# A change to a kernel

A Trainium2 kernel in raw Bass. Each change is traced through the code before it is run; then its result is given, and at the end why.

## The inputs

From the reference program:

~~~python
D_MODEL = 1024
BATCH = 1
SEQ = 2048
DEPTH = 1
DEC_BATCH = 8
DEC_SEQ = 16
PAST_LEN = 1024
CHUNK = 64
WINDOW = 128
WINDOW_CHUNKS = WINDOW // CHUNK
HEAD_DIM = 64
N_Q_HEADS = 8
N_KV_HEADS = 2
GROUP = N_Q_HEADS // N_KV_HEADS
ATTN_WIDTH = N_Q_HEADS * HEAD_DIM
KV_WIDTH = N_KV_HEADS * HEAD_DIM
CONV_CH = 512
CONV_K = 31
FFN_K = 3
D_FF = 2816
N_BUCKETS = 32
MAX_DISTANCE = 128
RMS_EPS = 1e-6
LN_EPS = 1e-5
NEG = -1e30
IN_SIZES = (ATTN_WIDTH, KV_WIDTH, KV_WIDTH, CONV_CH, CONV_CH, D_MODEL, D_MODEL)
IN_WIDTH = sum(IN_SIZES)
IN_SPLITS = tuple(int(s) for s in np.cumsum(IN_SIZES)[:-1])
kernel_name = "hybrid_swa_conformer_convffn_stream_step"
_drawn_inputs = setup_inputs
def setup_inputs(seed: int = 0) -> dict:
    key = jax.random.key(seed)
    ks = iter(jax.random.split(key, 40))
    f32 = jnp.float32
    def nrm(shape, scale):
        return jax.random.normal(next(ks), shape, f32) * scale
    def gain(shape):
        return 1.0 + nrm(shape, 0.05)
    L = DEPTH
    return {
        "x_prompt": nrm((BATCH, SEQ, D_MODEL), 1.0),
        "x_sample": nrm((DEC_BATCH, DEC_SEQ, D_MODEL), 1.0),
        "cache_k": nrm((L, DEC_BATCH, WINDOW, N_KV_HEADS, HEAD_DIM), 1.0),
        "cache_v": nrm((L, DEC_BATCH, WINDOW, N_KV_HEADS, HEAD_DIM), 1.0),
        "cache_conv": nrm((L, DEC_BATCH, CONV_K - 1, CONV_CH), 0.5),
        "cache_ffn": nrm((L, DEC_BATCH, FFN_K - 1, D_FF), 1.0),
        "c_prompt": nrm((BATCH, D_MODEL), 1.0),
        "c_sample": nrm((DEC_BATCH, D_MODEL), 1.0),
        "rel_table": nrm((N_BUCKETS, N_Q_HEADS), 0.5),
        "w_ada": nrm((L, D_MODEL, 6 * D_MODEL), 0.5 * D_MODEL ** -0.5),
        "b_ada": nrm((L, 6 * D_MODEL), 0.02),
        "g_pre_mix": gain((L, D_MODEL)),
        "g_post_mix": gain((L, D_MODEL)),
        "g_pre_ffn": gain((L, D_MODEL)),
        "g_post_ffn": gain((L, D_MODEL)),
        "w_in": nrm((L, D_MODEL, IN_WIDTH), D_MODEL ** -0.5),
        "sinks": nrm((L, N_Q_HEADS), 1.0),
        "w_o_attn": nrm((L, ATTN_WIDTH, D_MODEL), ATTN_WIDTH ** -0.5),
        "conv_w": nrm((L, CONV_K, CONV_CH), CONV_K ** -0.5),
        "conv_b": nrm((L, CONV_CH), 0.02),
        "ln_g": gain((L, CONV_CH)),
        "ln_b": nrm((L, CONV_CH), 0.02),
        "w_pw": nrm((L, CONV_CH, D_MODEL), CONV_CH ** -0.5),
        "w_out": nrm((L, D_MODEL, D_MODEL), D_MODEL ** -0.5),
        "w_gate": nrm((L, D_MODEL, D_FF), D_MODEL ** -0.5),
        "w_up": nrm((L, D_MODEL, D_FF), D_MODEL ** -0.5),
        "ffn_conv_w": nrm((L, FFN_K, D_FF), FFN_K ** -0.5),
        "ffn_conv_b": nrm((L, D_FF), 0.02),
        "w_down": nrm((L, D_FF, D_MODEL), D_FF ** -0.5),
    }
def setup_inputs(seed=0):
    import zlib
    import numpy as np
    out = dict(_drawn_inputs(seed))
    spreads = {}
    factors = {'g_post_mix': 3.793,
     'g_post_ffn': 4.095,
     'sinks': 8.0,
     'conv_b': 5.339,
     'ln_g': 3.453,
     'ln_b': 8.0,
     'ffn_conv_b': 8.0}
    for name, (base, spread) in spreads.items():
        noise = np.random.default_rng([zlib.crc32(name.encode()), seed]).standard_normal(out[name].shape)
        drawn = base * np.exp(spread * noise) if base else spread * noise
        out[name] = __import__('jax').numpy.asarray(drawn.astype(out[name].dtype))
    for name, factor in factors.items():
        out[name] = (out[name] * factor).astype(out[name].dtype)
    return out
~~~

## The kernel

This version passes the check below. Parts that the changes do not touch are left out, as marked.

~~~python
from contextlib import ExitStack, contextmanager
import numpy as np
import concourse.bass as bass
from concourse import mybir
ALU = mybir.AluOpType
ACT = mybir.ActivationFunctionType
AX = mybir.AxisListType
F32 = mybir.dt.float32
F16 = mybir.dt.float16
P = 128
D = 1024
KD = D // P
CHUNK = 64
HD = 64
CT = 4
TAPS = 31
FT = 22
FTAPS = 3
STREAMS = 8
SQ = 16
SKEYS = CHUNK + SQ
NVEC = 1 + STREAMS
# ... lines 23 to 25 left out
WSCALE = 64.0
UNSCALE = 1.0 / WSCALE
PROMPT = (704, 704, 640)
SAMPLE = (0, 0, STREAMS * SQ)
BLOCK = (352, 352, 384)
GROUPS = 3
T = 768
# ... lines 33 to 36 left out
U_IN, U_MIX, U_OUT, U_UP, U_DOWN, UNITS = 0, 30, 38, 46, 90, 106
KMAX = 11
T_IN, T_MIX, T_OUT, T_UP, T_DOWN, TILES = 0, 30, 46, 54, 98, 106
S_IN, S_MIX, S_OUT, S_UP, S_DOWN, STEPS = 0, 30, 46, 54, 98, 114
# ... lines 41 to 51 left out
SUM = events("pre", "mean", "var", "post", "ffn", "end")
# ... lines 53 to 55 left out
def steps_done(g, step, b=1):
    return 2 * (g * STEPS + step) + b + 1
def read_done(g, tile, parity, b):
    return g * TILES + tile + b + 1 - parity
def pieces(g, b):
    lo, hi = b * BLOCK[g], (b + 1) * BLOCK[g]
    if SAMPLE[g] and b == 1:
        return [(lo, PROMPT[g] - lo, False), (PROMPT[g], SAMPLE[g], True)]
    return [(lo, hi - lo, False)]
def streaming_layer(nc, x, w8, w11, w_ada, b_ada, cond, gains, rel, onehot, headmask, identity, sinks, sinks_s,
# ... lines 66 to 68 left out
    with ExitStack() as ctx:
# ... lines 70 to 73 left out
        def sem(name):
            return ctx.enter_context(nc.semaphore(name))
        main = bank("main", [P, 4, 512])
        ps_score = bank("ps_score", [P, 2, 512])
        ps_av = bank("ps_av", [P, 512])
        ps_pt = bank("ps_pt", [P, 512])
# ... lines 80 to 82 left out
        shared = sb("shared", [P, 18432])
        gates = shared[:, 0:16 * T].rearrange("p (m t) -> p m t", m=16)
        q = shared[:, 16 * T:20 * T].rearrange("p (m t) -> p m t", m=4)
        att = shared[:, 20 * T:24 * T].bitcast(F16).rearrange("p (s m t) -> p s m t", s=2, m=4)
# ... lines 87 to 90 left out
        dw = xres_words[:, 0:CT * T].rearrange("p (c t) -> p c t", c=CT)
# ... lines 92 to 101 left out
        yc = yc_words[:, :].bitcast(F16).rearrange("p (s c t) -> p s c t", s=2, c=CT)
# ... lines 103 to 106 left out
        kk = sb("kk", [P, CHUNK + T])
        vv = sb("vv", [P, CHUNK + T])
        glu = sb("glu", [P, CT, TAPS - 1 + 704])
        glu_s = sb("glu_s", [P, CT, STREAMS, TAPS - 1 + SQ])
        ks = sb("ks", [P, STREAMS, SKEYS])
        vw = sb("vw", [P, STREAMS, SKEYS])
# ... lines 113 to 115 left out
        newt, acc, acc_next = (small[:, n, :] for n in (0, 2, 4))
# ... lines 117 to 125 left out
        ident = sb("ident", [P, P])
        ones = sb("ones", [P, P])
        silu_c = sb("silu_c", [P, KD, NVEC])
# ... lines 129 to 143 left out
        cond_sb = shared[:, 0:KD * NVEC].rearrange("p (k n) -> p k n", k=KD)
        tanh_c = shared[:, 256:256 + KD * NVEC].rearrange("p (k n) -> p k n", k=KD)
# ... lines 146 to 151 stand in the diff
        first_in = sem("first_in")
        consts_in = sem("consts_in")
        x_in = [sem(f"x_in{b}") for b in range(2)]
        ada_in = [sem(f"ada_in{s}") for s in range(4)]
        w_in = [sem(f"w_in{s}") for s in range(2)]
        stored = sem("stored")
        w_hi = sem("w_hi")
        w_lo = sem("w_lo")
# ... lines 160 to 165 stand in the diff
        sq_ready = sem("sq_ready")
        out_sq = sem("out_sq")
# ... lines 168 to 171 left out
        ss_acc = sem("ss_acc")
        ss_mm = sem("ss_mm")
# ... lines 174 to 185 left out
        scores = sem("scores")
# ... lines 187 to 193 left out
        centred = sem("centred")
# ... lines 195 to 198 left out
        yc_ready = sem("yc_ready")
# ... lines 200 to 206 left out
        dve_own = sem("dve_own")
        dve_conv = sem("dve_conv")
        act_own = sem("act_own")
        block = ctx.enter_context(nc.Block())
        class Own:
# ... lines 212 to 218 left out
            def link(self, ins):
                self.mark(ins)
                self.wait()
            @contextmanager
            def loop(self, lo, hi, steps):
                at = self.n
                with self.eng.Fori(lo, hi) as i:
                    self.extra = (i - lo) * steps
                    yield i
                assert self.n - at == steps, (self.n - at, steps)
                self.extra = 0
                self.n = at + steps * (hi - lo)
        firsts = [(cond_sb, cond), (rel_sb, rel), (oh_sb, onehot), (ident[:, :], identity)]
        consts = [(gain_sb[:, :, :], gains), (bada_sb[:, :], b_ada), (mask_sb[:, :], headmask), (sink_sb[:, :], sinks),
                  (sink_s_sb[:, :], sinks_s), (convw_sb[:, :, :], conv_w), (convb_sb[:, :], conv_b),
                  (lng_sb[:, :], ln_g), (lnb_sb[:, :], ln_b), (fw_sb[:, :, :], fconv_w), (fb_sb[:, :], fconv_b),
                  (ks[:, :, 0:CHUNK], k_hist), (vw[:, :, 0:CHUNK], v_hist),
                  (ffn_hist_sb[:, :, :, :], ffn_hist)] + [
                  (glu_s[:, c, :, 0:TAPS - 1], conv_hist[:, c, :, :]) for c in range(CT)]
        CONSTS = 16 * len(consts)
# ... lines 239 to 245 stand in the diff
            sp.dma_start(y[:, :, START[g] + c0:START[g] + c1], xres[:, :, c0:c1]).then_inc(stored, 16)
        def apply_steps(g, index):
# ... lines 248 to 252 left out
        def paired(g, step, unit, b):
            return steps_done(g, step - 1) + 2 * b + unit + 1
# ... lines 255 to 257 left out
        def _(sp):
            for dst, src in firsts:
                sp.dma_start(dst, src).then_inc(first_in, 16)
            def load_x(g, b, again=False):
                c = slice(b * BLOCK[g], (b + 1) * BLOCK[g])
                src = x[:, :, START[g] + c.start:START[g] + c.stop]
                dst = xres[:, :, c] if again else scratch[b][:, :, 0:BLOCK[g]]
                sp.dma_start(dst, src).then_inc(x_in[b], 16)
# ... lines 266 to 270 left out
            for dst, src in consts:
                sp.dma_start(dst, src).then_inc(consts_in, 16)
            for n in range(ADA_PAIRS):
                if n >= 4:
                    sp.wait_ge(ada_mm, n - 3)
                sp.dma_start(ada_raw[:, 2 * (n % 4):2 * (n % 4) + 2, :, :],
                             w_ada[2 * n:2 * n + 2, :, :, :].rearrange("u p k n -> p u k n"))\
                  .then_inc(ada_in[n % 4], 16)
# ... lines 279 to 286 stand in the diff
                        sp.wait_ge(ada_mm, ADA_PAIRS + 4 * (i - LATE_PAIR - 1) + s + 1)
                    sp.dma_start(ada_late[s], w_ada[bass.ds(2 * KD + 4 * (i - LATE_PAIR) + s, 1), :, :, :]
                                 .rearrange("u p k n -> p (u k) n")).then_inc(ada_in[s], 16)
            for g in range(GROUPS):
                if g > 0:
                    for s in range(2):
                        sp.wait_ge(w_lo, g * UNITS + s - 1)
                        unit8(s, s)
                    sp.wait_ge(mm, 2 * g * STEPS)
# ... lines 296 to 299 left out
                def units8(lo, hi, late=False):
                    with sp.Fori(lo, hi) as i:
# ... lines 302 to 309 stand in the diff
                        sp.wait_ge(att_ready, ITEM0[g + 1])
                        for b in range(2):
# ... lines 312 to 318 stand in the diff
                        units8(lo, hi)
                for lo, hi in ((0, 2), (2, KD)):
                    if lo > 0 and g < GROUPS - 1:
                        sp.wait_ge(gelu_ready, 2 * (g + 1) * FT)
                        load_x(g + 1, 0)
                    with sp.Fori(lo, hi) as i:
                        for s in range(2):
                            sp.wait_ge(w_lo, g * UNITS + U_DOWN + 2 * i + s - 1)
# ... lines 327 to 329 left out
            for b in range(2):
                sp.wait_ge(y_ready, 2 * (GROUPS - 1) + b + 1)
# ... lines 332 to 357 left out
        def _(pe):
            def split_product(out, s, kw, nk, moving, k0, cols, start, stop, parts=None):
# ... lines 360 to 369 left out
            def column_sums(g, kind, b):
                B = BLOCK[g]
                pe.wait_ge(ss_acc, ACC[kind, g, b])
                pe.matmul(ps_score[:, b, 0:B], ones[:, :], acc[:, b * B:(b + 1) * B], start=True, stop=True)\
                  .then_inc(ss_mm, 1)
            def token_sums(g, kind, b):
                B, Q = BLOCK[g], BLOCK[g] // 4
# ... lines 377 to 386 left out
            def spread(g, kind, b):
                Q = BLOCK[g] // 4
# ... lines 389 to 393 left out
            def psum_free(g, tile, b, parity):
                if isinstance(tile, int) and g * TILES + tile < 2:
                    return
                pe.wait_ge(free[parity], read_done(g, tile - 2, parity, b))
            def plain(g, unit, tile, parity, b):
                pe.wait_ge(w_lo, g * UNITS + unit + 1)
                psum_free(g, tile, b, parity)
                cols = slice(b * BLOCK[g], (b + 1) * BLOCK[g])
                split_product(main[:, 2 * parity + b, 0:BLOCK[g]], parity, 0, KD, hm, 0, cols,
                              True, True).then_inc(mm, 1)
# ... lines 404 to 415 left out
            def item_transpose(g, n):
                pe.wait_ge(probs, ITEM0[g] + n + 1)
                for r in range(4):
                    ins = pe.transpose(ps_pt[:, P * r:P * r + P], prob[:, P * r:P * r + P], ident[:, :])
                ins.then_inc(pt_ready, 1)
            def item_output(g, n):
                pe.wait_ge(pt_copied, ITEM0[g] + n + 1)
                for j in range(2):
                    ins = pe.matmul(ps_av[64 * j:64 * j + 64, P:P + 256], vtok[:, 64 * j:64 * j + 64],
                                    pt[:, 256 * j:256 * j + 256], start=True, stop=True)
                ins.then_inc(av_ready, 1)
            def sample_scores(g, n):
                item = ITEM0[g] + n
# ... lines 429 to 436 left out
            def sample_transpose(g, n):
                pe.wait_ge(probs, ITEM0[g] + n + 1)
                for s in range(4):
                    ins = pe.transpose(ps_pt[0:SKEYS, P * s:P * s + P], prob[:, SKEYS * s:SKEYS * s + SKEYS],
                                       ident[:, :])
                ins.then_inc(pt_ready, 1)
            def sample_output(g, n):
# ... lines 444 to 463 left out
                token_sums(0, "pre", b)
                spread(0, "pre", b)
# ... lines 466 to 498 stand in the diff
                for unit in range(2):
                    plain(g, unit, unit, unit, 0)
                if g > 0:
                    token_sums(g, "pre", 1)
                    spread(g, "pre", 1)
# ... lines 504 to 543 stand in the diff
                                  w_out_parts[:, slot]).then_inc(mm, 1)
                pe.wait_ge(mg_lo, g * 2 * KD + 2 * KD - 1)
                for n in range(2):
                    pe.wait_ge(w_lo, g * UNITS + U_OUT + n + 1)
                    out_pass(0, n, n, w_out_slot(n), 0)
                with pe.Fori(1, 4) as i:
                    for s in range(2):
                        pe.wait_ge(w_lo, g * UNITS + U_OUT + 2 * i + s + 1)
# ... lines 552 to 598 left out
        def _(act):
            own = Own(act, act_own)
            def high(g, unit, s, nk, steps, n=None):
                act.wait_ge(w_in[s], 8 * (g * UNITS + unit - s) + 16)
                if steps is not None:
                    act.wait_ge(mm, steps)
                dst = whl[:, s, 0, 0:nk, :] if n is None else w_out_parts[:, w_out_slot(n), 0]
                act.activation(dst, raw[:, s, 0:nk, :], ACT.Copy, scale=WSCALE)
                act.activation(raw[:, s, 0:nk, :], raw[:, s, 0:nk, :], ACT.Copy, scale=WSCALE).then_inc(w_hi, 1)
            def tile_read(g, step, b):
                act.wait_ge(mm, steps_done(g, step, b))
            def blk(g, b):
                return slice(b * BLOCK[g], (b + 1) * BLOCK[g])
# ... lines 612 to 617 left out
            def high_of_h(g, b, index, steps):
                for k in steps:
                    act.wait_ge(xa_ready, apply_base(g, index) + k + 1)
                    c0, w, _ = pieces(g, b)[-1 if k == KD else 0]
                    at = c0 - b * BLOCK[g]
# ... lines 623 to 632 left out
            def stage_prompt(g, n):
                item = ITEM0[g] + n
# ... lines 635 to 639 left out
            def exp_item(g, n, width):
                act.wait_ge(shifted, ITEM0[g] + n + 1)
                act.activation(esink[:, :], esink[:, :], ACT.Exp)
                act.activation(prob[:, 0:width], prob[:, 0:width], ACT.Exp).then_inc(exped, 1)
            def copy_prompt(g, n):
                act.wait_ge(pt_ready, ITEM0[g] + n + 1)
                act.activation(vtok[:, 0:P], ps_av[:, 0:P], ACT.Copy)
                act.activation(pt, ps_pt[:, :], ACT.Copy).then_inc(pt_copied, 1)
            def stage_sample(g, n):
# ... lines 649 to 651 left out
                for j in range(2):
                    for m in range(4):
                        ins = act.activation(
                            qz[64 * j:64 * j + 64, :, :].rearrange("p s (t h) -> p s t h", h=8)[:, :, :, 4 * j + m],
                            q[64 * j:64 * j + 64, m, c0:c0 + 4 * SQ].rearrange("p (s t) -> p s t", s=4), ACT.Copy)
                ins.then_inc(staged, 1)
            def copy_sample(g, n):
                act.wait_ge(pt_ready, ITEM0[g] + n + 1)
# ... lines 660 to 669 stand in the diff
                tile_read(g, step, b)
# ... lines 671 to 697 stand in the diff
            for g in range(GROUPS):
                B = BLOCK[g]
                if g == 0:
                    for b in range(2):
                        act.wait_ge(x_in[b], 16)
                        square(scratch[b][:, :, 0:B], squares_first[b][:, :, 0:B])
# ... lines 704 to 709 stand in the diff
                    square(scratch[1][:, :, 0:B], squares_later[:, :, 0:B])
                    act.wait_ge(y_ready, 2 * g)
                    all_high_of_h(g, 0, 0)
# ... lines 713 to 761 stand in the diff
                for b in range(2):
                    sqrt_of(g, "var", b)
                for b in range(2):
                    act.wait_ge(ln_ready, 2 * g + b + 1)
                    for c in range(CT):
                        ins = act.activation(dw[:, c, blk(g, b)], dw[:, c, blk(g, b)], ACT.Identity,
                                             scale=lng_sb[:, c:c + 1], bias=lnb_sb[:, c:c + 1])
                    own.link(ins)
                    act.activation(q[:, :, blk(g, b)], dw[:, :, blk(g, b)], ACT.Tanh).then_inc(silu_ready, 1)
                for b in range(2):
                    act.wait_ge(swish_ready, 2 * g + b + 1)
                    act.activation(yc[:, 0, :, blk(g, b)], dw[:, :, blk(g, b)], ACT.Copy).then_inc(yc_hi, 1)
                def mix(m, s, last=False):
                    high(g, U_MIX + m + 1, 1 - s, KD, steps_done(g, S_MIX + 2 * m - 1), 0 if last else None)
                    for b in range(2):
                        act.wait_ge(mg_ready, 2 * (g * KD + m) + b + 1)
                        act.activation(hm[:, 0, bass.ds(m, 1), blk(g, b)].rearrange("p o t -> p (o t)"),
                                       small[:, 2, blk(g, b)], ACT.Copy, scale=0.5 * UNSCALE).then_inc(mg_hi, 1)
# ... lines 780 to 913 left out
        def _(dve):
            own = Own(dve, dve_own)
            def blk(g, b):
                return slice(b * BLOCK[g], (b + 1) * BLOCK[g])
# ... lines 918 to 956 left out
            def feature_sum(dst, src):
                return dve.tensor_reduce(dst, src.rearrange("p k t -> p t k"), AX.X, ALU.add)
            def reciprocal_root(g, kind, b, scale, eps):
                Q = BLOCK[g] // 4
# ... lines 961 to 976 left out
            def over_tiles(a, n):
                return a.unsqueeze(1).broadcast_to([P, n, a.shape[1]])
# ... lines 979 to 1072 left out
            def sample_logits(g, n):
                dve.wait_ge(scores, ITEM0[g] + n + 1)
                own.link(dve.tensor_tensor(prob[:, 0:4 * SKEYS].rearrange("p (s w) -> p s w", s=4),
                                           ps_score[:, 0, 0:4 * SKEYS].rearrange("p (s w) -> p s w", s=4),
                                           over_tiles(bias_s[:, :], 4), ALU.add))
                shift_rows(SKEYS, sink_s_sb[:, 0:1].broadcast_to([P, 4]))
# ... lines 1079 to 1088 left out
            def normalise(g, n, keys):
                dve.wait_ge(exped, ITEM0[g] + n + 1)
                own.link(dve.tensor_reduce(rowsum[:, :], rows(keys), AX.X, ALU.add))
                own.link(dve.tensor_tensor(rowsum[:, :], rowsum[:, :], esink[:, :], ALU.add))
                own.link(dve.reciprocal(rowsum[:, :], rowsum[:, :]))
                dve.tensor_tensor(rows(keys), rows(keys), over_keys(rowsum[:, :], keys), ALU.mult).then_inc(probs, 1)
            def attention_out(g, n):
                dve.wait_ge(av_ready, ITEM0[g] + n + 1)
                src = ps_av[:, P:P + 256].rearrange("p (m t) -> p m t", m=4)
                cols = bass.ds(n * CHUNK, CHUNK)
                own.link(dve.tensor_copy(att[:, 0, :, cols], src))
                dve.tensor_tensor(att[:, 1, :, cols], src, att[:, 0, :, cols], ALU.subtract).then_inc(att_ready, 1)
            def sample_out(g, n):
# ... lines 1102 to 1104 left out
                hi, lo = (att[:, part, :, c0:c0 + 4 * SQ].rearrange("p m (s t) -> p m s t", s=4) for part in (0, 1))
                for m in range(4):
                    own.mark(dve.tensor_copy(hi[:, m], src[:, m]))
                own.wait()
# ... lines 1109 to 1121 stand in the diff
                    if sample:
                        out = glu_s[:, bass.ds(c, 1), :, TAPS - 1:TAPS - 1 + SQ].rearrange("p o s t -> p (o s) t")
                        value, gate = (a.rearrange("p (s t) -> p s t", t=SQ) for a in (value, gate))
# ... lines 1125 to 1127 left out
                ins.then_inc(free[1], 1)
# ... lines 1129 to 1132 left out
            def conv_taps(g, c, taps, count):
                parts = conv_parts(g)
                for j in taps:
                    for n, (c0, w, sample) in enumerate(parts):
# ... lines 1137 to 1145 left out
                        else:
                            dve.wait_ge(dve_conv, count + len(parts) * (j - 1) + n + 1)
                            ins = dve.scalar_tensor_tensor(out=out, in0=src, scalar=tap, in1=out,
                                                           op0=ALU.mult, op1=ALU.add)
                        ins.then_inc(dve_conv, 1)
            conv_done = [0]
            for g in range(GROUPS):
                B = BLOCK[g]
                if g == 0:
                    for b in range(2):
# ... lines 1156 to 1163 stand in the diff
                    for k in range(KD):
                        low_of_h(g, 0, 0, k)
                    reciprocal_root(g, "pre", 1, 1.0 / D, RMS_EPS)
# ... lines 1167 to 1169 left out
                if SAMPLE[g]:
                    dve.memset(qz, 0.0).then_inc(qz_cleared, 1)
# ... lines 1172 to 1222 stand in the diff
                    reciprocal_root(g, "var", b, 1.0 / (CT * P), LN_EPS)
                    dve.tensor_tensor(dw[:, :, blk(g, b)], dw[:, :, blk(g, b)], over_tiles(rstd(g, "var", b), CT),
                                      ALU.mult).then_inc(ln_ready, 1)
# ... lines 1226 to 1230 left out
                for b in range(2):
                    dve.wait_ge(yc_hi, 2 * g + b + 1)
                    dve.tensor_tensor(yc[:, 1, :, blk(g, b)], dw[:, :, blk(g, b)], yc[:, 0, :, blk(g, b)],
                                      ALU.subtract).then_inc(yc_ready, 1)
# ... lines 1235 to 1374 left out
def kernel(**inputs):
# ... lines 1376 to 1382 left out
    def tiles(w):
        return w.reshape(w.shape[0] // P, P, w.shape[1] // P, P).transpose(2, 1, 0, 3)
    w_in = a["w_in"][0]
    pairs = np.arange(512).reshape(2, 4, HD).transpose(1, 0, 2).reshape(-1)
    wq, wk, wv, wa, wb, wga, wgb = np.split(w_in, np.cumsum([512, 128, 128, 512, 512, 1024]), axis=1)
# ... lines 1388 to 1394 stand in the diff
    for j in range(4):
        rel4[j, :, j] = a["rel_table"]
    c_all = np.concatenate([a["c_prompt"], a["c_sample"]], axis=0)
# ... lines 1398 to 1401 left out
    ins = {
# ... lines 1403 to 1411 left out
        "headmask": np.tile(np.eye(8, dtype=np.float32), (SQ, 1)),
        "identity": np.eye(P, dtype=np.float32),
        "sinks": sink_rows,
        "sinks_s": np.tile(sinks, SQ)[:, None],
# ... lines 1416 to 1448 left out
        return np.concatenate([old, new.transpose(1, 2, 0)], axis=1).reshape(1, STREAMS, 128, 2, HD)
# ... lines 1450 to 1457 left out
~~~

## The check

Each version is built for the chip and then run in the instruction-level simulator with its race detector on. The run must end, and the outputs must be finite and agree with the reference within bounds. A version can fail by a data race, a semaphore race, a deadlock, NaN or inf, wrong values, a read of memory that it has not written, or a refusal by the build. The simulator fills memory that was never written with NaN and refuses most reads of bytes that still belong to an earlier tile. The race detector takes semaphore waits and drains, with what follows from them, as order. Queue order serves between TensorE's matmuls and transposes, except in the row-tile case below; on another engine it does not order a compute instruction's write after an earlier compute instruction's read, whatever the distance. It also counts as data races, when nothing orders them, two engines on one PSUM bank and 32-partition quadrant, reads included; two matmuls from different row tiles of one tiling mode into one bank and quadrant; and two Pool instructions in which different Q7 cores both read or both write the same 16 partitions, the cores being counted from each operand's start partition. A wait on an engine's compute instruction covers its earlier compute instructions. Most reads of SBUF or PSUM bytes last written under another tensor's name are refused, padding included.

## Change 1, to the kernel above

~~~diff
--- before.py
+++ after.py
@@ -146,6 +146,7 @@
         oh_sb = shared[:, 512:512 + 8 * 191].rearrange("p (x r) -> p x r", r=8)
         rel_sb = shared[:, 384:416]
         bias_prod = shared[:, 2304:2304 + SKEYS * 8].rearrange("p (w h) -> p w h", h=8)
+        ada_rows = shared[0:NVEC, 12288:12288 + 2 * D]
         ada_raw = shared[:, 4096:4096 + 8 * KD * P].rearrange("p (s k n) -> p s k n", s=8, k=KD)
         ada_late = [yc_words[:, n * KD * P:(n + 1) * KD * P].rearrange("p (k n) -> p k n", k=KD) for n in range(3)] + [
             small[:, 3:5, :].rearrange("p a t -> p (a t)")[:, 0:KD * P].rearrange("p (k n) -> p k n", k=KD)]
@@ -160,6 +161,8 @@
         mm = sem("mm")
         free = [sem(f"free{p}") for p in range(2)]
         ada_mm = sem("ada_mm")
+        ada_copied = sem("ada_copied")
+        ada_turned = sem("ada_turned")
         bias_mm = sem("bias_mm")
         cond_tanh = sem("cond_tanh")
         cond_ready = sem("cond_ready")
@@ -239,7 +242,7 @@
         FIRSTS = 16 * len(firsts)
         ADA_PAIRS = 2 * KD // 2
         ADA_LATE = 4 * KD
-        LATE_PAIR = 5
+        LATE_PAIR = 1
         OUTPUTS = 6 + 10
         def store_y(sp, g, b):
             c0, c1 = b * BLOCK[g], (b + 1) * BLOCK[g]
@@ -279,8 +282,8 @@
                 if n == 3:
                     for s in range(2):
                         unit8(s, s)
-            def late_units(i):
-                for s in range(4):
+            def late_units(i, slots):
+                for s in slots:
                     if isinstance(i, int):
                         sp.wait_ge(h_ready, 2)
                     else:
@@ -302,8 +305,8 @@
                         for s in range(2):
                             sp.wait_ge(w_lo, g * UNITS + 2 * i + s - 1)
                             unit8(2 * i + s, s)
-                        if late:
-                            late_units(i)
+                            if late:
+                                late_units(i, (2 * s, 2 * s + 1))
                 for lo, hi in ((1, U_OUT // 2), (U_OUT // 2, U_DOWN // 2)):
                     if lo > 1:
                         sp.wait_ge(yc_ready, 2 * g + 2)
@@ -312,7 +315,7 @@
                             load_x(g, b, again=True)
                     if g == 0 and lo == 1:
                         units8(lo, LATE_PAIR + 1)
-                        late_units(LATE_PAIR)
+                        late_units(LATE_PAIR, range(4))
                         units8(LATE_PAIR + 1, LATE_PAIR + ADA_LATE // 4, True)
                         units8(LATE_PAIR + ADA_LATE // 4, hi)
                     else:
@@ -466,33 +469,40 @@
             pe.wait_ge(cond_ready, 1)
             for n in range(ADA_PAIRS):
                 pe.wait_ge(ada_in[n % 4], 16 * (n // 4) + 16)
-                for u in range(2):
-                    for k in range(KD):
-                        ins = pe.matmul(ps_pt[:, NVEC * (2 * n + u):NVEC * (2 * n + u + 1)],
-                                        ada_raw[:, 2 * (n % 4) + u, k, :], silu_c[:, k, :],
-                                        start=(k == 0), stop=(k == KD - 1))
+                if n >= 2:
+                    pe.wait_ge(ada_copied, n - 1)
+                out = (ps_av, ps_pt)[n % 2][0:NVEC, 0:2 * P].rearrange("p (u n) -> p u n", u=2)
+                for k in range(KD):
+                    ins = pe.matmul(out, silu_c[:, k, :], ada_raw[:, 2 * (n % 4):2 * (n % 4) + 2, k, :],
+                                    start=(k == 0), stop=(k == KD - 1))
                 ins.then_inc(ada_mm, 1)
-            def late_products(i, half):
-                for s in range(4):
-                    pe.wait_ge(ada_in[s], 16 * (i - LATE_PAIR + 1 + ADA_PAIRS // 4))
-                    for k in range(KD):
-                        ins = pe.matmul(ps_score[:, half, bass.ds(256 + NVEC * (4 * (i - LATE_PAIR - 4 * half) + s),
-                                                                  NVEC)],
-                                        ada_late[s][:, k, :], silu_c[:, k, :], start=(k == 0), stop=(k == KD - 1))
-                    ins.then_inc(ada_mm, 1)
+            pe.wait_ge(ada_copied, ADA_PAIRS)
+            for u in range(2 * KD):
+                ins = pe.transpose(ps_pt[:, 256 + NVEC * u:256 + NVEC * u + NVEC], ada_rows[:, P * u:P * u + P],
+                                   ident[0:NVEC, 0:NVEC])
+            ins.then_inc(ada_turned, 1)
+            def late_product(i, half, s):
+                pe.wait_ge(ada_in[s], 16 * (i - LATE_PAIR + 1 + ADA_PAIRS // 4))
+                at = 256 + NVEC * (4 * (i - LATE_PAIR - 4 * half) + s)
+                for k in range(KD):
+                    ins = pe.matmul(ps_score[:, half, bass.ds(at, NVEC)],
+                                    ada_late[s][:, k, :], silu_c[:, k, :], start=(k == 0), stop=(k == KD - 1))
+                ins.then_inc(ada_mm, 1)
             PROMPT_ITEM = (item_scores, item_transpose, item_output)
-            SAMPLE_ITEM = (sample_scores, sample_transpose, sample_output)
-            def pair(g, n, item, kinds):
+            def pair(g, n, kinds=None, late=None):
+                def between(slot, part):
+                    if kinds and part is not None:
+                        kinds[part](g, n - 4)
+                    if late is not None:
+                        late_product(n, late, slot)
                 plain(g, 2 * n, 2 * n, 0, 0)
-                if kinds:
-                    kinds[0](g, item)
+                between(0, 0)
                 plain(g, 2 * n, 2 * n, 0, 1)
+                between(1, None)
                 plain(g, 2 * n + 1, 2 * n + 1, 1, 0)
-                if kinds:
-                    kinds[1](g, item)
+                between(2, 1)
                 plain(g, 2 * n + 1, 2 * n + 1, 1, 1)
-                if kinds:
-                    kinds[2](g, item)
+                between(3, 2)
             for g in range(GROUPS):
                 B = BLOCK[g]
                 pe.wait_ge(h_ready, 4 * g + 1)
@@ -504,40 +514,53 @@
                 pe.wait_ge(h_ready, 4 * g + 2)
                 for unit in range(2):
                     plain(g, unit, unit, unit, 1)
-                with pe.Fori(1, 3) as i:
-                    pair(g, i, None, None)
+                late = 0 if g == 0 else None
+                with pe.Fori(1, 4) as i:
+                    pair(g, i, late=late)
+                pair(g, 4, PROMPT_ITEM, late=late)
                 if g == 0:
-                    for i in range(3, LATE_PAIR):
-                        pair(g, i, i - 3, PROMPT_ITEM)
-                    for half in range(2):
-                        with pe.Fori(LATE_PAIR + 4 * half, LATE_PAIR + 4 * half + 4) as i:
-                            pair(g, i, i - 3, PROMPT_ITEM)
-                            late_products(i, half)
+                    with pe.Fori(5, 9) as i:
+                        pair(g, i, PROMPT_ITEM, late=1)
+                with pe.Fori(9 if g == 0 else 5, 14) as i:
+                    pair(g, i, PROMPT_ITEM)
+                plain(g, 28, 28, 0, 0)
+                if g < GROUPS - 1:
+                    item_scores(g, 10)
+                    plain(g, 28, 28, 0, 1)
+                    plain(g, 29, 29, 1, 0)
+                    item_transpose(g, 10)
+                    for b in range(2):
+                        column_sums(g, "mean", b)
+                    plain(g, 29, 29, 1, 1)
+                    item_output(g, 10)
                 else:
-                    with pe.Fori(3, 13) as i:
-                        pair(g, i, i - 3, PROMPT_ITEM)
-                if g < GROUPS - 1:
-                    pair(g, 13, 10, PROMPT_ITEM)
-                    pair(g, 14, None, None)
-                else:
-                    pair(g, 13, 10, SAMPLE_ITEM)
-                    pair(g, 14, 11, SAMPLE_ITEM)
-                for b in range(2):
-                    column_sums(g, "mean", b)
+                    sample_scores(g, 10)
+                    plain(g, 28, 28, 0, 1)
+                    sample_transpose(g, 10)
+                    plain(g, 29, 29, 1, 0)
+                    sample_output(g, 10)
+                    sample_scores(g, 11)
+                    plain(g, 29, 29, 1, 1)
+                    sample_transpose(g, 11)
+                    sample_output(g, 11)
+                    for b in range(2):
+                        column_sums(g, "mean", b)
                 for b in range(2):
                     token_sums(g, "var", b)
                     spread(g, "var", b)
+                def mix(m, s):
+                    pe.wait_ge(w_lo, g * UNITS + U_MIX + m + 1)
+                    for half, src in ((0, att), (1, yc)):
+                        if half == 1:
+                            pe.wait_ge(yc_ready, 2 * g + 2)
+                        for b in range(2):
+                            psum_free(g, T_MIX + 2 * m + half, b, half)
+                            split_product(main[:, 2 * half + b, 0:B], s, 4 * half, 4, src, 0,
+                                          slice(b * B, (b + 1) * B), True, True).then_inc(mm, 1)
                 pe.wait_ge(att_ready, ITEM0[g + 1])
-                pe.wait_ge(yc_ready, 2 * g + 2)
                 with pe.Fori(0, 4) as i:
                     for s in range(2):
-                        m = 2 * i + s
-                        pe.wait_ge(w_lo, g * UNITS + U_MIX + m + 1)
-                        for half, src in ((0, att), (1, yc)):
-                            for b in range(2):
-                                psum_free(g, T_MIX + 2 * m + half, b, half)
-                                split_product(main[:, 2 * half + b, 0:B], s, 4 * half, 4, src, 0,
-                                              slice(b * B, (b + 1) * B), True, True).then_inc(mm, 1)
+                        mix(2 * i + s, s)
                 def out_pass(b, n, s, slot, first):
                     pe.wait_ge(free[s], g * TILES + T_OUT + KD // 2 * b + first)
                     split_product(main[:, 2 * s + b, 0:B], s, 0, KD, hm, 0, slice(b * B, (b + 1) * B), True, True,
@@ -660,10 +683,12 @@
                 act.activation(vtok_s[0:SKEYS, :], ps_score[0:SKEYS, 1, :], ACT.Copy)
                 act.activation(pt[0:SKEYS, :], ps_pt[0:SKEYS, :], ACT.Copy).then_inc(pt_copied, 1)
             PROMPT_ITEM = (stage_prompt, lambda g, n: exp_item(g, n, 512), copy_prompt)
-            SAMPLE_ITEM = (stage_sample, lambda g, n: exp_item(g, n, 4 * SKEYS), copy_sample)
             def glu_tanh(g, step, b):
-                tile_read(g, step, b)
-                act.wait_ge(free[1], read_done(g, step - 1, 1, b))
+                if isinstance(step, int) and step == 0:
+                    act.wait_ge(mm, paired(g, S_IN, 0, b))
+                else:
+                    tile_read(g, step, b)
+                    act.wait_ge(free[1], read_done(g, step - 1, 1, b))
                 act.activation(small[:, 0, blk(g, b)], main[:, b, 0:BLOCK[g]], ACT.Tanh, scale=0.5 * UNSCALE)\
                    .then_inc(free[0], 1)
             def gate_tanh(g, step, parity, b):
@@ -671,27 +696,40 @@
                 act.activation(gates[:, bass.ds(step - 14, 1), blk(g, b)].rearrange("p o t -> p (o t)"),
                                main[:, 2 * parity + b, 0:BLOCK[g]], ACT.Tanh, scale=0.5 * UNSCALE)\
                    .then_inc(free[parity], 1)
-            def pair(g, n, item, kinds, what):
+            def q_tile(g, step, parity, b):
+                read_out(g, step, parity, b, q[:, step - 2, blk(g, b)], UNSCALE * HD ** -0.5).then_inc(free[parity], 1)
+            def kv_tile(g, step, parity, b):
+                dst, dst_s = ((kk, ks), (vv, vw))[parity]
+                if b == 0 and g > 0:
+                    own.link(act.activation(dst[:, 0:CHUNK], dst[:, PROMPT[g - 1]:PROMPT[g - 1] + CHUNK], ACT.Copy))
+                tile_read(g, step, b)
+                for c0, w, sample in pieces(g, b):
+                    at = c0 - b * BLOCK[g]
+                    src = main[:, 2 * parity + b, at:at + w]
+                    if sample:
+                        ins = act.activation(dst_s[:, :, CHUNK:SKEYS],
+                                             src.rearrange("p (s t) -> p s t", t=SQ), ACT.Copy, scale=UNSCALE)
+                    else:
+                        ins = act.activation(dst[:, CHUNK + c0:CHUNK + c0 + w], src, ACT.Copy, scale=UNSCALE)
+                ins.then_inc(free[parity], 1)
+            def pair(g, n, tile, kinds=None):
+                item = n - 4
                 if kinds:
                     kinds[0](g, item)
                 high(g, 2 * n + 1, 1, KD, steps_done(g, 2 * n - 1))
-                if what == "glu":
-                    glu_tanh(g, 2 * n, 0)
-                else:
-                    gate_tanh(g, 2 * n, 0, 0)
+                tile(g, 2 * n, 0, 0)
                 if kinds:
                     kinds[1](g, item)
-                if what == "glu":
-                    glu_tanh(g, 2 * n, 1)
-                else:
-                    gate_tanh(g, 2 * n, 0, 1)
+                tile(g, 2 * n, 0, 1)
                 high(g, 2 * n + 2, 0, KD, steps_done(g, 2 * n))
-                if what != "glu":
-                    gate_tanh(g, 2 * n + 1, 1, 0)
+                if tile is not glu_gate:
+                    tile(g, 2 * n + 1, 1, 0)
                 if kinds:
                     kinds[2](g, item)
-                if what != "glu":
-                    gate_tanh(g, 2 * n + 1, 1, 1)
+                if tile is not glu_gate:
+                    tile(g, 2 * n + 1, 1, 1)
+            def glu_gate(g, step, parity, b):
+                glu_tanh(g, step, b)
             def read_out(g, step, parity, b, dst, scale):
                 tile_read(g, step, b)
                 return act.activation(dst, main[:, 2 * parity + b, 0:BLOCK[g]], ACT.Copy, scale=scale)
@@ -704,6 +742,10 @@
                         sqrt_of(g, "pre", b)
                     high(0, 0, 0, KD, None)
                     high(0, 1, 1, KD, None)
+                    for n in range(ADA_PAIRS):
+                        act.wait_ge(ada_mm, n + 1)
+                        act.activation(ada_rows[:, 2 * P * n:2 * P * n + 2 * P],
+                                       (ps_av, ps_pt)[n % 2][0:NVEC, 0:2 * P], ACT.Copy).then_inc(ada_copied, 1)
                     all_high_of_h(g, 0, 0)
                 else:
                     act.wait_ge(x_in[1], 16 * (2 * g + 1))
@@ -713,49 +755,36 @@
                     sqrt_of(g, "pre", 1)
                 all_high_of_h(g, 1, 1)
                 for b in range(2):
-                    for m in range(2):
-                        act.wait_ge(mm, paired(g, S_IN, m, b))
-                        act.activation(q[:, m, blk(g, b)], main[:, 2 * m + b, 0:B], ACT.Copy,
-                                       scale=UNSCALE * HD ** -0.5).then_inc(free[m], 1)
-                        if b == 1:
-                            high(g, m + 2, m, KD, paired(g, S_IN, m, 1))
-                for m in range(2, 4):
-                    if m == 3:
-                        high(g, m + 1, 0, KD, steps_done(g, m - 1))
-                    for b in range(2):
-                        read_out(g, m, m - 2, b, q[:, m, blk(g, b)], UNSCALE * HD ** -0.5).then_inc(free[m - 2], 1)
-                for p, dst, dst_s in ((0, kk, ks), (1, vv, vw)):
-                    m = 4 + p
-                    high(g, m + 1, (m + 1) % 2, KD, steps_done(g, m - 1))
-                    if g > 0:
-                        own.link(act.activation(dst[:, 0:CHUNK], dst[:, PROMPT[g - 1]:PROMPT[g - 1] + CHUNK], ACT.Copy))
-                    for b in range(2):
-                        tile_read(g, m, b)
-                        for c0, w, sample in pieces(g, b):
-                            at = c0 - b * B
-                            src = main[:, 2 * p + b, at:at + w]
-                            if sample:
-                                ins = act.activation(dst_s[:, :, CHUNK:SKEYS],
-                                                     src.rearrange("p (s t) -> p s t", t=SQ), ACT.Copy, scale=UNSCALE)
-                            else:
-                                ins = act.activation(dst[:, CHUNK + c0:CHUNK + c0 + w], src, ACT.Copy, scale=UNSCALE)
-                        ins.then_inc(free[p], 1)
+                    glu_tanh(g, 0, b)
+                high(g, 2, 0, KD, paired(g, S_IN, 0, 1))
+                act.wait_ge(free[1], read_done(g, 1, 1, 1))
+                for n in range(1, 3):
+                    pair(g, n, q_tile)
+                pair(g, 3, kv_tile)
                 if g > 0:
                     act.wait_ge(stored, 16 * 2 * g)
                 for p in range(2):
-                    act.wait_ge(free[p], g * TILES + 6)
-                if g == 0:
-                    pair(g, 3, 0, PROMPT_ITEM, "glu")
-                with own.loop(4 if g == 0 else 3, 7, 0) as i:
-                    pair(g, i, i - 3, PROMPT_ITEM, "glu")
-                with own.loop(7, 13, 0) as i:
-                    pair(g, i, i - 3, PROMPT_ITEM, "gates")
+                    act.wait_ge(free[p], g * TILES + 8)
+                pair(g, 4, glu_gate, PROMPT_ITEM)
+                with own.loop(5, 7, 0) as i:
+                    pair(g, i, glu_gate, PROMPT_ITEM)
+                with own.loop(7, 14, 0) as i:
+                    pair(g, i, gate_tanh, PROMPT_ITEM)
                 if g < GROUPS - 1:
-                    pair(g, 13, 10, PROMPT_ITEM, "gates")
-                    pair(g, 14, None, None, "gates")
+                    pair(g, 14, gate_tanh, PROMPT_ITEM)
                 else:
-                    pair(g, 13, 10, SAMPLE_ITEM, "gates")
-                    pair(g, 14, 11, SAMPLE_ITEM, "gates")
+                    stage_sample(g, 10)
+                    high(g, 29, 1, KD, steps_done(g, 27))
+                    gate_tanh(g, 28, 0, 0)
+                    exp_item(g, 10, 4 * SKEYS)
+                    gate_tanh(g, 28, 0, 1)
+                    copy_sample(g, 10)
+                    high(g, 30, 0, KD, steps_done(g, 28))
+                    gate_tanh(g, 29, 1, 0)
+                    stage_sample(g, 11)
+                    exp_item(g, 11, 4 * SKEYS)
+                    gate_tanh(g, 29, 1, 1)
+                    copy_sample(g, 11)
                 for b in range(2):
                     act.wait_ge(centred, 2 * g + b + 1)
                     square(dw[:, :, blk(g, b)], q[:, :, blk(g, b)])
@@ -1109,13 +1138,14 @@
                 for m in range(4):
                     ins = dve.tensor_tensor(lo[:, m], src[:, m], hi[:, m], ALU.subtract)
                 ins.then_inc(att_ready, 1)
-            PROMPT_ITEM = (logits, lambda g, n: normalise(g, n, P), attention_out)
-            SAMPLE_ITEM = (sample_logits, lambda g, n: normalise(g, n, SKEYS), sample_out)
+            def glu_pass(c):
+                return 0 if isinstance(c, int) and c == 0 else 6 + 2 * c
             def glu_tile(g, c, b):
+                step = glu_pass(c)
                 th = small[:, 0, blk(g, b)]
-                dve.wait_ge(free[0], read_done(g, 6 + 2 * c, 0, b))
+                dve.wait_ge(free[0], read_done(g, step, 0, b))
                 own.link(dve.tensor_scalar(th, th, 0.5 * UNSCALE, 0.5 * UNSCALE, ALU.mult, ALU.add))
-                dve.wait_ge(mm, steps_done(g, 7 + 2 * c, b))
+                dve.wait_ge(mm, steps_done(g, step + 1, b))
                 for c0, w, sample in pieces(g, b):
                     at = c0 - b * BLOCK[g]
                     value, gate = main[:, 2 + b, at:at + w], small[:, 0, c0:c0 + w]
@@ -1156,8 +1186,8 @@
                         square_sum(g, "pre", b, squares_first[b][:, :, 0:B])
                         reciprocal_root(g, "pre", b, 1.0 / D, RMS_EPS)
                     bias_tables()
-                    dve.wait_ge(ada_mm, ADA_PAIRS)
-                    coefficients(ps_pt[:, 0:2 * KD * NVEC], 0)
+                    dve.wait_ge(ada_turned, 1)
+                    coefficients(ps_pt[:, 256:256 + 2 * KD * NVEC], 0)
                     modulated(g, 0, 0, scratch[0], rstd(g, "pre", 0))
                 else:
                     square_sum(g, "pre", 1, squares_later[:, :, 0:B])
@@ -1172,51 +1202,65 @@
                 if g > 0:
                     own.link(dve.tensor_copy(glu[:, :, 0:TAPS - 1],
                                              glu[:, :, PROMPT[g - 1]:PROMPT[g - 1] + TAPS - 1]))
-                def glu_pair(c, first_chunk=False):
-                    logits(g, c, first_chunk)
-                    normalise(g, c, P)
-                    for b in range(2):
-                        glu_tile(g, c, b)
-                    attention_out(g, c)
-                if g == 0:
-                    glu_pair(0, True)
-                with own.loop(1 if g == 0 else 0, CT, 10) as c:
-                    glu_pair(c)
-                dve.wait_ge(free[1], read_done(g, 13, 1, 1))
+                for b in range(2):
+                    glu_tile(g, 0, b)
                 per_tile = TAPS * len(conv_parts(g))
-                def gate_pair(c, half, item, kinds):
-                    count = conv_done[0] + c * per_tile
-                    taps = (range(0, 16), range(16, TAPS))[half]
-                    if kinds:
-                        kinds[0](g, item)
-                    conv_taps(g, c, taps[:8], count)
-                    if kinds:
-                        kinds[1](g, item)
-                    conv_taps(g, c, taps[8:], count)
-                    if kinds:
-                        kinds[2](g, item)
-                with own.loop(0, 3, 16) as c:
-                    gate_pair(c, 0, 2 * c + 4, PROMPT_ITEM)
-                    gate_pair(c, 1, 2 * c + 5, PROMPT_ITEM)
-                if g < GROUPS - 1:
-                    gate_pair(3, 0, 10, PROMPT_ITEM)
-                    gate_pair(3, 1, None, None)
-                else:
-                    gate_pair(3, 0, 10, SAMPLE_ITEM)
-                    gate_pair(3, 1, 11, SAMPLE_ITEM)
+                def taps(c, lo, hi):
+                    conv_taps(g, c, range(lo, hi), conv_done[0] + c * per_tile)
+                def glu_whole(c):
+                    dve.wait_ge(free[1], read_done(g, glu_pass(c) + 1, 1, 1))
+                glu_whole(0)
+                taps(0, 0, TAPS)
+                def item_pair(item, c, lo, hi, glu_c=None):
+                    logits(g, item, g == 0 and isinstance(item, int) and item == 0)
+                    mid = (lo + hi) // 2
+                    taps(c, lo, mid)
+                    normalise(g, item, P)
+                    if glu_c is not None:
+                        glu_tile(g, glu_c, 0)
+                    taps(c, mid, hi)
+                    attention_out(g, item)
+                    if glu_c is not None:
+                        glu_tile(g, glu_c, 1)
+                THIRDS = (0, 11, 21, TAPS)
+                item_pair(0, 0, 0, 0, 1)
+                glu_whole(1)
+                item_pair(1, 1, THIRDS[0], THIRDS[1], 2)
+                item_pair(2, 1, THIRDS[1], THIRDS[2], 3)
+                item_pair(3, 1, THIRDS[2], THIRDS[3])
+                glu_whole(3)
+                with own.loop(2, CT, 24) as c:
+                    for third in range(3):
+                        item_pair(3 * c - 2 + third, c, THIRDS[third], THIRDS[third + 1])
                 conv_done[0] += CT * per_tile
-                dve.wait_ge(dve_conv, conv_done[0])
                 if g == 0:
                     dve.wait_ge(ada_mm, ADA_PAIRS + ADA_LATE)
                     for half in range(2):
                         coefficients(ps_score[:, half, 256:256 + 2 * KD * NVEC], 2 + 2 * half)
-                for b in range(2):
-                    feature_sum(acc[:, blk(g, b)], dw[:, :, blk(g, b)]).then_inc(ss_acc, 1)
-                for b in range(2):
-                    dve.wait_ge(ss_mm, SUM["mean", g, b])
-                    own.link(dve.tensor_scalar(newt[:, blk(g, b)], ps_score[:, b, 0:B], 1.0 / (CT * P), None, ALU.mult))
-                    dve.tensor_tensor(dw[:, :, blk(g, b)], dw[:, :, blk(g, b)], over_tiles(newt[:, blk(g, b)], CT),
-                                      ALU.subtract).then_inc(centred, 1)
+                def channel_sums():
+                    dve.wait_ge(dve_conv, conv_done[0])
+                    for b in range(2):
+                        feature_sum(acc[:, blk(g, b)], dw[:, :, blk(g, b)]).then_inc(ss_acc, 1)
+                def centre():
+                    for b in range(2):
+                        dve.wait_ge(ss_mm, SUM["mean", g, b])
+                        own.link(dve.tensor_scalar(newt[:, blk(g, b)], ps_score[:, b, 0:B], 1.0 / (CT * P), None,
+                                                   ALU.mult))
+                        dve.tensor_tensor(dw[:, :, blk(g, b)], dw[:, :, blk(g, b)],
+                                          over_tiles(newt[:, blk(g, b)], CT), ALU.subtract).then_inc(centred, 1)
+                if g < GROUPS - 1:
+                    logits(g, 10)
+                    channel_sums()
+                    normalise(g, 10, P)
+                    centre()
+                    attention_out(g, 10)
+                else:
+                    for item in (10, 11):
+                        sample_logits(g, item)
+                        normalise(g, item, SKEYS)
+                        sample_out(g, item)
+                    channel_sums()
+                    centre()
                 for b in range(2):
                     square_sum(g, "var", b, q[:, :, blk(g, b)])
                 for b in range(2):
@@ -1388,7 +1432,7 @@
     glu_units = np.stack([tiles(wb), tiles(wa)], axis=1).reshape(8, P, KD, P)
     mix_units = np.concatenate([tiles(a["w_o_attn"][0][pairs]), tiles(a["w_pw"][0])], axis=2)
     up_units = np.stack([tiles(a["w_gate"][0]), tiles(a["w_up"][0])], axis=1).reshape(2 * FT, P, KD, P)
-    w8 = np.concatenate([tiles(wq[:, pairs]), tiles(wk), tiles(wv), glu_units, tiles(wga), tiles(wgb),
+    w8 = np.concatenate([glu_units[:2], tiles(wq[:, pairs]), tiles(wk), tiles(wv), glu_units[2:], tiles(wga), tiles(wgb),
                          mix_units, tiles(a["w_out"][0]), up_units], axis=0)
     w11 = tiles(a["w_down"][0]).reshape(KD, P, 2, KMAX, P).transpose(0, 2, 1, 3, 4).reshape(2 * KD, P, KMAX, P)
     rel4 = np.zeros((4, 32, 4, 8), np.float32)
~~~

### Trace

1. Hunks in order.
- Setup: new view `ada_rows = shared[0:9, 12288:14336]`, new semaphores `ada_copied` and `ada_turned`, and `LATE_PAIR` 5→1.
- SP: `late_units(i, slots)` is split two slots per unit.
- PE: the early ada products are transposed, alternating `ps_av`/`ps_pt`, followed by 16 transposes into `ps_pt[:, 256:400]`. `late_product` is now called per slot inside `pair`. Items move to pairs 4..14. `mix` waits for `yc_ready` later.
- ACT: glu tile 0 comes first, then q, k, v, and the `stored` wait now stands after pair 3. ACT also copies the ada rows.
- DVE: `glu_pass`, early conv taps, items spread among taps, `channel_sums`, `centre`.
- Host: `w8` unit order changes.

2. Space of `ada_rows`. `ada_raw` is 4096 + 8·8·128 = 4096..12288, so it ends where `ada_rows` starts. `q` is 12288..15360, so `ada_rows` shares bytes with `q`. The first `q_tile` (step 2) is written by ACT after `tile_read`, a wait on `mm`. Those matmuls follow the transposes on PE, and the Trainium skill's TensorE page states that matmuls complete in program order. This is closed. Where `squares_first` and `scratch` lie is left out.

3. Early ada loop. For n=0 the output is `ps_av[0:9, 0:256]`, and for n=1 `ps_pt`. For n=2 PE waits `ada_copied >= 1`, which is ACT's copy of n=0. For n=7 it waits 6, the copy of n=5 from `ps_pt`. Stationary `silu_c[:, k, :]` is [128, 9] and moving is [128, 2, 128], so the output is 9 × 256, within one bank. ACT writes columns 256n..256n+255, and for n=7 these end at 2048. The transposes wait for `ada_copied` 8, read [9, 128] blocks against `ident[0:9, 0:9]`, and the last column is 256+144=400. DVE reads after `ada_turned`. The values agree with the old layout. Whether the bias products use `ps_av` is in left-out lines.

4. Does this loop hang? SP needs `ada_mm >= n-3` from n=4. PE at n=2 needs ACT's first copy, which stands behind `sqrt_of` and `high(0,0)`, `high(0,1)`. Units 0 and 1 are loaded by SP at n==3, before any wait on `ada_mm`. The sums for `sqrt_of` precede the ada loop on PE. There is no cycle.

5. Late products. SP sends i=1 after `units8(1, 2)`, then i=2..16 two slots per unit. PE's calls are i=1..3 with half 0, i=4 with half 0, and i=5..8 with half 1. Indices for half 0 are 4·(i-1)+s = 0..15, and for half 1 4·(i-5)+s = 0..15. With 4·KD = 32 units, `ADA_LATE // 4` = 8, so i runs 1..8 and SP's range (2, 9) agrees. Waits on `ada_in[s]` are 16·(i-1+1+2): 48 for i=1, after two early loads per slot. The counts hold.

6. What surrounds a late product when the pair also has an item? Pair 4 calls `between(0, 0)`: `kinds[0](g, n - 4)`, that is `item_scores(0, 0)`, and at once `late_product(4, 0, 0)`, which writes `ps_score[:, 0, 256+NVEC*12 ...]`. In the old code all four late products stood after `kinds[2]`, whose `pe.wait_ge(pt_copied, ...)` follows `probs` and hence the DVE's `logits`. That order has gone for slots 0 and 1.

7. Does the DVE read that bank meanwhile? `logits` and `item_scores` are partly left out. However, a prompt item has 4 × 128 = 512 score columns (`prob[:, P * r:P * r + P]`, r<4), `ps_score` has two 512-column banks, and columns 256..399 of each half must survive the items until `coefficients(ps_score[:, half, 256:...])`. That leaves columns 0..255 of both banks for the scores. `sample_logits` shows the DVE reading `ps_score` after `scores`. So `logits(0)` reads bank 0 while `late_product(4, 0, 0)` writes it, on the same quadrants.

8. Could another wait order the two? `late_product` waits only `ada_in[s]`. That DMA follows `ada_mm` of the previous i and the weight waits, none of which names the DVE's read of item n-4. Between slots 0 and 1 PE runs `plain(g, 2n, ..., 1)`, which waits on `w_lo` and `free[0]` for tile 2n-2; pairs 4 to 6 free those from earlier steps. Slot 2 does come after `item_transpose`, whose `probs` wait covers `logits`. Slots 0 and 1 stay open for i=4 (half 0) and i=5..8 (half 1). The skill's PSUM page states that disjoint columns of one bank and quadrant still collide, so this is a bank conflict.

9. The moved `stored` wait. `dw` is `xres_words[:, 0:CT * T]`, and `store_y` sends `xres` to DRAM. Formerly ACT waited `stored >= 16*2*g` before the first `glu_tanh`; the DVE's `glu_tile` waited on that `free[0]`, and the taps came later. Now `glu_tanh(g, 0, b)` runs before the wait. The DVE then does `glu_tile(g, 0, b)`, `glu_whole(0)` (a wait on its own `free[1]`) and `taps(0, 0, TAPS)`, whose output goes to `dw`. At g=1 no printed line orders these writes after the store DMA's reads of `xres`. Lines 1167 to 1169 and 1137 to 1145 could hold a wait but are left out. This is a second likely race, met later.

10. Remaining places. `w8` is now [wb0, wa0, q×4, k, v, rest of glu]; units 0,1 are glu, 2..5 q, 6,7 k,v, and `q_tile` writes `q[:, step - 2]`. `glu_pass(1)` = 8 fits. `THIRDS` spans 31 taps; c=2 gives items 4..6 and c=3 gives 7..9, then 10. `mix` waits `yc_ready` before its `yc` half. `column_sums` overwrites `ps_score` 256..351 only after `ss_acc`, which follows `coefficients`. These agree.

11. Weighing. The addressing and counts hold. The PE writes of late slots 0 and 1 into a `ps_score` bank that the DVE's `logits` reads are unordered on every schedule already in group 0, and the `dw` writes against the `xres` store follow in group 1. Both are the same kind of fault. The forecast is a data race reported on a PSUM bank; what remains uncertain is the unprinted bodies of `item_scores` and `logits`.

Verdict before the run: it fails with a data race (chance of passing: 9 in 100).

### Result

The version failed with a data race.

~~~text
PsumBankConflict: PSUM bank conflict (core 0): DVE READ(ps_score) and the earlier PE WRITE(ps_score) both use PSUM bank 4, partitions 0-31, and nothing orders them: the earlier instruction is PE instruction #697 and engine DVE is only synchronized with PE instructions through #689.
Prior Instruction I-1302 :  PE Matmult out=[dt.float32@ps_score_set+364:[[1024, 128], [1, 9]]] in=[dt.float32@silu_c_set+63:[[72, 128], [1, 9]], dt.float32@yc_words_set+896:[[3072, 128], [1, 128]]] start_tensor_calc=False stop_tensor_calc=True tile_size=(128, 128) tile_position=(0, 0)  update:S[ada_mm]++1
Current Instruction I-10929 : DVE TensorTensor wait:S[scores]>=1 out=[dt.float32@xres_words_set+3072:[[6144, 128], [1, 256]]] in=[dt.float32@ps_score_set:[[1024, 128], [1, 256]], dt.float32@bias_set:[[512, 128], [1, 256]]] op=AluOpType.add  update:S[dve_own]++1
~~~

## Trying a fix

Steps 6 to 8 found it: `ps_score+364` is 256+9·12, slot 0 at i=4; DVE has synchronised with PE #689, while the product ends at #697. Slots 0 and 1 must precede `item_scores`. Likewise `coefficients` must precede `probs` 11 yet follow `scores` 11; step 9's taps need `stored`.

~~~diff
--- before.py
+++ after.py
@@ -491,17 +491,21 @@
             PROMPT_ITEM = (item_scores, item_transpose, item_output)
             def pair(g, n, kinds=None, late=None):
-                def between(slot, part):
-                    if kinds and part is not None:
+                def item_part(part):
+                    if kinds:
                         kinds[part](g, n - 4)
+                def late_slots(*slots):
                     if late is not None:
-                        late_product(n, late, slot)
+                        for slot in slots:
+                            late_product(n, late, slot)
                 plain(g, 2 * n, 2 * n, 0, 0)
-                between(0, 0)
+                late_slots(0, 1)
+                item_part(0)
                 plain(g, 2 * n, 2 * n, 0, 1)
-                between(1, None)
                 plain(g, 2 * n + 1, 2 * n + 1, 1, 0)
-                between(2, 1)
+                item_part(1)
+                late_slots(2)
                 plain(g, 2 * n + 1, 2 * n + 1, 1, 1)
-                between(3, 2)
+                item_part(2)
+                late_slots(3)
             for g in range(GROUPS):
                 B = BLOCK[g]
@@ -1211,4 +1215,6 @@
                     dve.wait_ge(free[1], read_done(g, glu_pass(c) + 1, 1, 1))
                 glu_whole(0)
+                if g > 0:
+                    dve.wait_ge(stored, 16 * 2 * g)
                 taps(0, 0, TAPS)
                 def item_pair(item, c, lo, hi, glu_c=None):
@@ -1234,8 +1240,4 @@
                         item_pair(3 * c - 2 + third, c, THIRDS[third], THIRDS[third + 1])
                 conv_done[0] += CT * per_tile
-                if g == 0:
-                    dve.wait_ge(ada_mm, ADA_PAIRS + ADA_LATE)
-                    for half in range(2):
-                        coefficients(ps_score[:, half, 256:256 + 2 * KD * NVEC], 2 + 2 * half)
                 def channel_sums():
                     dve.wait_ge(dve_conv, conv_done[0])
@@ -1251,4 +1253,8 @@
                 if g < GROUPS - 1:
                     logits(g, 10)
+                    if g == 0:
+                        dve.wait_ge(ada_mm, ADA_PAIRS + ADA_LATE)
+                        for half in range(2):
+                            coefficients(ps_score[:, half, 256:256 + 2 * KD * NVEC], 2 + 2 * half)
                     channel_sums()
                     normalise(g, 10, P)
~~~

Slots 0 and 1 now follow the previous item's `probs` and precede this item's `scores`; slots 2 and 3 follow its `probs`. `ada_mm` keeps its slot order. The late coefficients are read while PE stays off `ps_score`, and the taps wait for the store. The chief risks are a store issued likely later than assumed, which would deadlock group 1, and another moved access in left-out bodies that the first conflict hid. Chance of passing: 70 in 100.

The patched version passed the check.

The run confirms that the patch cures the reported conflict; it was not run on a chip. "must precede `item_scores`" is too strong: after `item_transpose` also serves. The moved `coefficients`, where "must" is likewise one choice, and the `stored` wait were not tested alone. "taps need `stored`" rests on left-out lines: no printed line orders those writes after the store, but if a left-out line does, the added wait is redundant. "follow the previous item's `probs`" holds for pairs 5 to 8; pair 4 has no previous item. Slots 0 and 1 are no longer spread over two gaps of the pair.

## Why change 1 failed

The deciding rule is in the check's text and the PSUM page of the Trainium skill: two engines on one bank and quadrant collide whatever the address. In the kernel before the change, late products followed `kinds[2]`, behind the `probs` wait of the same item, and `coefficients` came before `column_sums` with no item's scores between.

A chip would be harmed when the accesses overlap: the page reports a collision error and wrong reads.

The trace in hindsight. The forecast was right on its main point. Steps 6 to 8 decided it, and the message confirms the 256-column read that step 7 inferred from partly left-out code.

Step 5: "then i=2..16 two slots per unit" is false; SP's range (2, 9) gives 2..8.

Step 9: "a second likely race", and step 11, which counts it as a fault, rest on left-out lines. No run shows that race: the failing run stopped before it could, and the patched version adds a wait there.

Step 10: "These agree" is not supported for `coefficients`: it checked `column_sums` only, while `item_scores(0, 10)` also writes those banks with no printed order, likely a second conflict. The patched version reads them after the `scores` wait of `logits(g, 10)`, which orders the two.

To carry over. When PE products that share a PSUM bank with another tile are moved between the steps of an item, check for each of the other engine's accesses to that bank and quadrant that a wait puts it before or after the product, and check the next writer after each moved read.
